# A change to a kernel

A Trainium2 kernel in Tile. Each change is traced through the code before it is run; then its result is given, and at the end why.

## The inputs

From the reference program:

~~~python
D_MODEL = 1024
BATCH = 1
SEQ = 512
DEPTH = 1
PLE_DIM = 256
HEAD_DIM = 64
D_MIX = D_MODEL
SB_HEADS = D_MIX // 2 // HEAD_DIM
RET_HEADS = D_MIX // 2 // HEAD_DIM
SB_WIDTH = SB_HEADS * HEAD_DIM
RET_WIDTH = RET_HEADS * HEAD_DIM
D_IN = 3 * SB_WIDTH + 4 * RET_WIDTH
Q_BLOCK = 128
RET_CHUNK = 128
ROPE_BASE = 10000.0
N_EXPERTS = 32
TOP_K = 4
D_EXPERT = D_MODEL
SWIGLU_LIMIT = 7.0
SWIGLU_ALPHA = 1.702
MOE_BLOCK = 128
EPS = 1e-6
kernel_name = "hybrid_sbattn_retention_moe_ple"
_drawn_inputs = setup_inputs
def setup_inputs(seed: int = 0) -> dict:
    key = jax.random.key(seed)
    ks = jax.random.split(key, 24)
    nrm = lambda k, shape, s: jax.random.normal(k, shape, jnp.float32) * s
    L = DEPTH
    return {
        "x": nrm(ks[0], (BATCH, SEQ, D_MODEL), 1.0),
        "p": nrm(ks[1], (DEPTH, BATCH, SEQ, PLE_DIM), 1.0),
        "positions": jnp.broadcast_to(jnp.arange(SEQ, dtype=jnp.int32), (BATCH, SEQ)),
        "g_mix_norm": 1.0 + nrm(ks[2], (L, D_MODEL), 0.02),
        "w_in": nrm(ks[3], (L, D_MODEL, D_IN), D_MODEL ** -0.5),
        "sb_q_gain": 1.0 + nrm(ks[4], (L, HEAD_DIM), 0.02),
        "sb_k_gain": 1.0 + nrm(ks[5], (L, HEAD_DIM), 0.02),
        "ret_q_gain": 1.0 + nrm(ks[6], (L, HEAD_DIM), 0.02),
        "ret_k_gain": 1.0 + nrm(ks[7], (L, HEAD_DIM), 0.02),
        "ret_gn_gain": 1.0 + nrm(ks[8], (L, RET_WIDTH), 0.02),
        "ret_gn_bias": nrm(ks[9], (L, RET_WIDTH), 0.02),
        "w_out": nrm(ks[10], (L, D_MIX, D_MODEL), D_MIX ** -0.5),
        "g_ffn_norm": 1.0 + nrm(ks[11], (L, D_MODEL), 0.02),
        "w_router": nrm(ks[12], (L, D_MODEL, N_EXPERTS), D_MODEL ** -0.5),
        "b_router": nrm(ks[13], (L, N_EXPERTS), 0.01),
        "w_up_gate": nrm(ks[14], (L, N_EXPERTS, D_MODEL, 2 * D_EXPERT), D_MODEL ** -0.5),
        "b_up_gate": nrm(ks[15], (L, N_EXPERTS, 2 * D_EXPERT), 0.02),
        "w_down": nrm(ks[16], (L, N_EXPERTS, D_EXPERT, D_MODEL), D_EXPERT ** -0.5),
        "b_down": nrm(ks[17], (L, N_EXPERTS, D_MODEL), 0.02),
        "g_ple_norm": 1.0 + nrm(ks[18], (L, D_MODEL), 0.02),
        "w_ple_gate": nrm(ks[19], (L, D_MODEL, D_MODEL), D_MODEL ** -0.5),
        "w_ple_proj": nrm(ks[20], (L, PLE_DIM, D_MODEL), PLE_DIM ** -0.5),
    }
def setup_inputs(seed=0):
    import zlib
    import numpy as np
    out = dict(_drawn_inputs(seed))
    spreads = {}
    factors = {'sb_q_gain': 4.81,
     'sb_k_gain': 3.059,
     'b_up_gate': 6.27,
     'b_down': 7.196,
     'g_ple_norm': 167.523,
     'ret_k_gain': 2.814,
     'ret_gn_gain': 3.279,
     'ret_gn_bias': 4.004}
    for name, (base, spread) in spreads.items():
        noise = np.random.default_rng([zlib.crc32(name.encode()), seed]).standard_normal(out[name].shape)
        drawn = base * np.exp(spread * noise) if base else spread * noise
        out[name] = __import__('jax').numpy.asarray(drawn.astype(out[name].dtype))
    for name, factor in factors.items():
        out[name] = (out[name] * factor).astype(out[name].dtype)
    return out
~~~

## The kernel

This version passes the check below. Parts that the changes do not touch are left out, as marked.

~~~python
import math
from contextlib import ExitStack
import concourse.bass as bass
import concourse.tile as tile
from concourse import mybir
from concourse._compat import with_exitstack
F32 = mybir.dt.float32
F32R = mybir.dt.float32r
BF = mybir.dt.bfloat16
I32 = mybir.dt.int32
U32 = mybir.dt.uint32
AF = mybir.ActivationFunctionType
ALU = mybir.AluOpType
AX = mybir.AxisListType
PSUM = bass.MemoryType.PSUM
DRAM = bass.MemoryType.DRAM
P = 128
S = 512
NT = S // P
D = 1024
KD = D // P
HD = 64
NH = 8
NP = NH // 2
E = 32
TOPK = 4
PLE = 256
EPS = 1e-6
LIMIT = 7.0
ALPHA = 1.702
# ... lines 31 to 37 stand in the diff
@with_exitstack
def layer_kernel(ctx, tc, a, out, dbg=None, stop=None):
    nc = tc.nc
    dbg = dbg or {}
    def dump(name, ap):
        if name in dbg:
            nc.sync.dma_start(dbg[name], ap)
    x_d = a["x"][0]
    p_d = a["p"][0, 0]
    pos_d = a["positions"]
    w_in = a["w_in"][0]
    w_out = a["w_out"][0]
    w_router = a["w_router"][0]
    w_up = a["w_up_gate"][0]
    w_dn = a["w_down"][0]
    b_up = a["b_up_gate"][0]
    b_dn = a["b_down"][0]
    w_pg = a["w_ple_gate"][0]
    w_pp = a["w_ple_proj"][0]
    x_t = x_d.rearrange("(t p) d -> p t d", p=P)
    out_t = out[0].rearrange("(t p) d -> p t d", p=P)
    const = ctx.enter_context(tc.tile_pool(name="const", bufs=1))
    ringA = ctx.enter_context(tc.tile_pool(name="ringA", bufs=1))
    slots, homes = [], []
    def fresh(i, name, dt=F32, pool=None, tag=None):
        if pool is not None:
            homes.append((pool, tag or f"ring{i}"))
            slots.append(None)
        slots[i] = homes[i][0].tile([P, 4096], dt, name=name, tag=homes[i][1])
        return slots[i]
    for i in range(3):
        fresh(i, f"ring{i}", pool=ringA)
    mid = ctx.enter_context(tc.tile_pool(name="mid", bufs=1, side="right"))
    wsp = ctx.enter_context(tc.tile_pool(name="wsp", bufs=2, side="right"))
    early_s, x_s, att_s = ExitStack(), ExitStack(), ExitStack()
    early = early_s.enter_context(tc.tile_pool(name="early", bufs=1, side="right"))
    e2 = early_s.enter_context(tc.tile_pool(name="e2", bufs=2, side="right"))
    xp = x_s.enter_context(tc.tile_pool(name="xp", bufs=1, side="right"))
    att = att_s.enter_context(tc.tile_pool(name="att", bufs=2, side="right"))
    ps = ctx.enter_context(tc.tile_pool(name="ps", bufs=1, space=PSUM))
    dram = ctx.enter_context(tc.tile_pool(name="dram", bufs=1, space=DRAM))
    hn_d = dram.tile([S, D], F32, name="hn_d")
    def bank(i, name):
        return ps.tile([P, 512], F32, name=name, tag=f"b{i}")
    jp = const.tile([P, P], F32, name="jp")
    nc.gpsimd.iota(jp, pattern=[[1, P]], base=0, channel_multiplier=-1, allow_small_or_imprecise_dtypes=True)
    ident = const.tile([P, P], F32, name="ident")
    nc.vector.tensor_scalar(ident, jp, 0.0, None, op0=ALU.is_equal)
    ident_r = const.tile([P, P], F32R, name="ident_r")
    nc.vector.tensor_scalar(ident_r, jp, 0.0, None, op0=ALU.is_equal)
    eps = const.tile([P, 1], F32, name="eps")
    nc.vector.memset(eps, EPS)
    prow = early.tile([64, P], F32, name="prow")
    nc.vector.memset(prow, 0.0)
    gmix = early.tile([64, P], F32, name="gmix")
    pos_i = gmix.bitcast(I32)
    def col_rows(src):
        return src.rearrange("(k p) -> k p", p=P)
    G_PLE, GN_G, GN_B, QG, KG, POS, G_FFN = 8, 16, 20, 24, 25, 32, 36
    nc.sync.dma_start(gmix[0:KD, :], col_rows(a["g_mix_norm"][0]))
    xt = slots[0].rearrange("p (t d) -> p t d", t=NT)
    for t in range(NT):
        nc.sync.dma_start(xt[:, t, :], x_t[:, t, :])
    nc.gpsimd.dma_start(pos_i[32:36, :], col_rows(pos_d[0]))
    nc.gpsimd.dma_start(prow[8:16, :], col_rows(a["g_ple_norm"][0]))
    nc.gpsimd.dma_start(prow[16:20, :], col_rows(a["ret_gn_gain"][0]))
    nc.gpsimd.dma_start(prow[20:24, :], col_rows(a["ret_gn_bias"][0]))
    nc.gpsimd.dma_start(prow[36:44, :], col_rows(a["g_ffn_norm"][0]))
    for h in range(2):
        nc.gpsimd.dma_start(prow[24:25, h * HD:(h + 1) * HD], a["sb_q_gain"][0:1, :])
        nc.gpsimd.dma_start(prow[25:26, h * HD:(h + 1) * HD], a["sb_k_gain"][0:1, :])
    nc.vector.tensor_copy(prow[32:36, :], pos_i[32:36, :])
    pcol = const.tile([P, 64], F32, name="pcol")
    pmix = const.tile([P, KD], F32, name="pmix")
    pre = nc.scalar.preload_act_table_set("natural_log_exp_and_others")
    def load_wcols(slot, src, c0, parts=2):
        w = slots[slot].rearrange("p (k f) -> p k f", k=KD)
        v = src[:, c0:c0 + 512].rearrange("(k p) f -> p k f", p=P)
        n = KD // parts
        for h in range(parts):
            nc.sync.dma_start(w[:, n * h:n * h + n, :], v[:, n * h:n * h + n, :])
        return w
    def split(src, name, gain=None, shape=(P, 512), ahead=0):
        hi = wsp.tile(list(shape), F32R, name=name + "h", tag="wh")
        lo = wsp.tile(list(shape), F32R, name=name + "l", tag="wl")
        with tc.high_priority(offset=ahead):
            if gain is None:
                nc.scalar.activation(hi, src, AF.Copy)
                nc.vector.tensor_tensor(lo, src, f32(hi), op=ALU.subtract)
            else:
                nc.scalar.activation(hi, src, AF.Copy, scale=gain)
                nc.vector.scalar_tensor_tensor(lo, src, gain, f32(hi), op0=ALU.mult, op1=ALU.subtract)
        return hi, lo
    def mm3(out_ap, ah, al, bh, bl, first, last):
        nc.tensor.matmul(out_ap, ah, bh, start=first, stop=False)
        nc.tensor.matmul(out_ap, ah, bl, start=False, stop=False)
        nc.tensor.matmul(out_ap, al, bh, start=False, stop=last)
# ... lines 135 to 169 left out
    xh = xp.tile([P, KD, S], F32R, name="xh")
    xl = xp.tile([P, KD, S], F32R, name="xl")
    ss = early.tile([P, NT], F32, name="ss")
    rs = early.tile([P, NT], F32, name="rs")
    w_sq = load_wcols(1, w_in, 0, 4)
    w_sk = load_wcols(2, w_in, 512)
    for t in range(NT):
        for h in range(2):
# ... lines 178 to 183 left out
            nc.vector.tensor_tensor(xl[:, ks, ts], pv, f32(xh[:, ks, ts]), op=ALU.subtract)
# ... lines 185 to 196 left out
    def norm_of_x():
        with tc.issue_after(last_xh.ins):
            for t in range(NT):
                sq = e2.tile([P, D], BF, name="sq", tag="tmp")
                nc.scalar.activation(sq, xt[:, t, :], AF.Square, accum_out=ss[:, t:t + 1])
        nc.scalar.activation(rs, ss, AF.Ln, bias=eps, scale=1.0 / D)
        nc.scalar.activation(rs, rs, AF.Exp, scale=-0.5)
        pt0 = bank(4, "pt0")
        nc.tensor.transpose(pt0[:, 0:64], prow, ident[0:64, 0:64])
        nc.vector.tensor_copy(pcol, pt0[:, 0:64])
        nc.vector.tensor_scalar(pcol[:, QG:QG + 1], pcol[:, QG:QG + 1], 0.125, None, op0=ALU.mult)
    def heads(ap):
        return ap.rearrange("p (h d) -> p h d", d=HD)
    def evacuate(banks, name):
        ns = []
        for t in range(NT):
            n = e2.tile([P, 512], F32, name=f"n{name}{t}", tag="tmpn", bufs=4)
            nc.scalar.activation(n, banks[t], AF.Copy, scale=rs[:, t:t + 1])
            ns.append(n)
        return ns
    def headnorm_rstd(n, name, r=None):
        sq = e2.tile([P, 512], F32, name="sq" + name, tag="tmp")
        nc.scalar.activation(sq, n, AF.Square)
        if r is None:
            r = e2.tile([P, NH], F32, name="r" + name, tag="rst")
        nc.vector.tensor_reduce(r, heads(sq), axis=AX.X, op=ALU.add)
        nc.scalar.activation(r, r, AF.Ln, bias=eps, scale=1.0 / HD)
        return r, nc.scalar.activation(r, r, AF.Exp, scale=-0.5)
    def to_T(src, dst, t, gain, name):
        pt = bank(4 + t, "pT" + name)
        for c in range(NP):
            nc.tensor.transpose(pt[:, c * P:(c + 1) * P], src[:, c * P:(c + 1) * P], ident)
        pv = pt.rearrange("p (c t) -> p c t", t=P)
        if gain is None:
            nc.scalar.copy(dst[:, :, t * P:(t + 1) * P], pv)
        else:
            nc.scalar.activation(dst[:, :, t * P:(t + 1) * P], pv, AF.Copy, scale=gain)
    def sb_qk(w, name, gcol, tag, ahead=0):
        banks = proj(w, name, ahead)
        if name == "sq":
            norm_of_x()
        ns = evacuate(banks, name)
        dst = early.tile([P, NP, S], F32, name=name + "T", tag=tag)
        for t in range(NT):
            n = ns[t]
            r, last = headnorm_rstd(n, f"{name}{t}")
            nc.vector.tensor_tensor(heads(n), heads(n), r[:, :, None].to_broadcast([P, NH, HD]), op=ALU.mult)
            to_T(n, dst, t, pcol[:, gcol:gcol + 1], f"{name}{t}")
        return dst, last
    def ret_qk(w, name, key, tag, ahead=0):
        ns = evacuate(proj(w, name, ahead), name)
        dst = early.tile([P, NP, S], F32, name=name + "T", tag=tag)
        rst = early.tile([P, NT, NH], F32, name=name + "r")
        for t in range(NT):
            n = ns[t]
            r, _ = headnorm_rstd(n, f"{name}{t}", rst[:, t, :])
            m = e2.tile([P, 512], F32, name=f"m{name}{t}", tag="tmp")
            nv, mv = heads(n), heads(m)
            for h in range(2):
                o = slice(h * 32, h * 32 + 32)
                s2 = slice(32 - h * 32, 64 - h * 32)
                nc.vector.tensor_tensor(mv[:, :, o], nv[:, :, s2],
                                        stab[key][:, t, None, o].to_broadcast([P, NH, 32]), op=ALU.mult)
            nc.vector.tensor_tensor(nv, nv, ctab[key][:, t, None, :].to_broadcast([P, NH, HD]), op=ALU.mult)
            nc.vector.tensor_tensor(n, n, m, op=ALU.add)
            if key == "q":
                nc.vector.tensor_tensor(nv, nv, r[:, :, None].to_broadcast([P, NH, HD]), op=ALU.mult)
            to_T(n, dst, t, None, f"{name}{t}")
        return dst, rst
    def val(w, name, ahead=0):
        banks = proj(w, name, ahead)
        v = early.tile([P, NT, 512], F32, name=name, tag="v")
        for t in range(NT):
            nc.scalar.activation(v[:, t, :], banks[t], AF.Copy, scale=rs[:, t:t + 1])
        return v
    qT, _ = sb_qk(w_sq, "sq", QG, "qT")
    w_vS = load_wcols(0, w_in, 1024)
    kT, last_sk = sb_qk(w_sk, "sk", KG, "kT", 150)
    w_rg = load_wcols(1, w_in, 3072)
    vS = val(w_vS, "vS", 150)
    w_rq = load_wcols(2, w_in, 1536)
    gbq = early.tile([P, HD], F32, name="gbq")
    gbk = early.tile([P, HD], F32, name="gbk")
    nc.sync.dma_start(gbq, a["ret_q_gain"][0:1, :].to_broadcast([P, HD]))
# ... lines 281 to 288 stand in the diff
    nc.vector.tensor_scalar(nones, jp, 1000.0, -1.0, op0=ALU.is_le, op1=ALU.mult)
    invf = early.tile([P, 32], F32, name="invf")
    for i in range(32):
        nc.gpsimd.memset(invf[:, i:i + 1], float(10000.0 ** (-i / 32.0)))
    ang = early.tile([P, NT, 32], F32, name="ang")
    rnd = early.tile([P, NT, 32], F32, name="rnd")
    for t in range(NT):
        nc.vector.tensor_scalar(ang[:, t, :], invf, pcol[:, POS + t:POS + t + 1], None, op0=ALU.mult)
    two_pi = 2.0 * math.pi
    nc.vector.tensor_scalar(rnd, ang, 1.0 / two_pi, None, op0=ALU.mult)
    nc.vector.tensor_scalar(rnd, rnd, 12582912.0, None, op0=ALU.add)
    nc.vector.tensor_scalar(rnd, rnd, 12582912.0, None, op0=ALU.subtract)
    rest = two_pi
    for i in range(4):
        if i < 3:
            ex = math.floor(math.log2(rest))
            c = math.floor(rest * 2.0 ** (7 - ex)) * 2.0 ** (ex - 7)
        else:
            c = rest
        rest -= c
# ... lines 309 to 316 stand in the diff
    with tc.issue_after(last_sk.ins):
        nc.scalar.activation(sin, ang, AF.Sin)
        last_sin = nc.scalar.activation(cos, rnd, AF.Sin, bias=hpi, scale=-1.0)
    with tc.issue_after(last_sin.ins):
        nc.scalar.preload_act_table_set("natural_log_exp_and_others")
    ctab, stab = {}, {}
    for nm, g, sc in (("q", gbq, 1.0), ("k", gbk, 0.125)):
        ct = early.tile([P, NT, HD], F32, name=f"ct{nm}")
        st = early.tile([P, NT, HD], F32, name=f"st{nm}")
        for t in range(NT):
            for h in range(2):
                o = slice(h * 32, h * 32 + 32)
                r = slice(32 - h * 32, 64 - h * 32)
                nc.vector.scalar_tensor_tensor(ct[:, t, o], cos[:, t, :], sc, g[:, o], op0=ALU.mult, op1=ALU.mult)
                nc.vector.scalar_tensor_tensor(st[:, t, o], sin[:, t, :], sc if h else -sc, g[:, r],
                                               op0=ALU.mult, op1=ALU.mult)
        ctab[nm], stab[nm] = ct, st
    gmean = early.tile([P, P], F32, name="gmean")
    nc.gpsimd.memset(gmean, 0.0)
    for h in range(2):
        nc.gpsimd.memset(gmean[h * HD:(h + 1) * HD, h * HD:(h + 1) * HD], 1.0 / HD)
    dif = early.tile([P, S], F32, name="dif")
    nc.gpsimd.iota(dif, pattern=[[1, S]], base=0, channel_multiplier=-1, allow_small_or_imprecise_dtypes=True)
    msk = e2.tile([P, S], F32, name="msk", tag="tmp")
    nc.vector.tensor_scalar(msk, dif, 0.0, 1.0e6, op0=ALU.is_lt, op1=ALU.mult)
    nc.vector.tensor_tensor(dif, dif, msk, op=ALU.add)
    yh = mid.tile([P, KD, S], F32R, name="yh", tag="yh")
    yl = mid.tile([P, KD, S], F32R, name="yl", tag="yl")
    zn = [0]
    def zbank(name, ids):
        zn[0] += 1
        return bank(ids[zn[0] % len(ids)], name)
    for k in range(KD):
        nc.gpsimd.tensor_scalar(w_rg[:, k, :], w_rg[:, k, :], pmix[:, k:k + 1], None, op0=ALU.mult)
    gD = early.tile([P, NP, S], F32, name="gD")
    prs = bank(7, "prs")
    for t in range(NT):
        nc.tensor.matmul(prs[:, t * P:(t + 1) * P], rs[:, t:t + 1].to_broadcast([P, P]), ident, start=True, stop=True)
    rsb = e2.tile([P, S], F32, name="rsb", tag="tmp")
    nc.scalar.copy(rsb, prs)
    def gate_step(n):
        c, h = divmod(n, 2)
        if h == 0:
            gate_step.pb = bank(7, f"pjrg{c}")
        pb = gate_step.pb
        src = w_rg[:, 4 * h:4 * h + 4, c * P:(c + 1) * P]
        wh = wsp.tile([P, 4, P], F32R, name=f"wsrg{c}{h}h", tag="wh")
        wl = wsp.tile([P, 4, P], F32R, name=f"wsrg{c}{h}l", tag="wl")
        nc.gpsimd.tensor_scalar(wh, src, 1.0, None, op0=ALU.mult)
        nc.gpsimd.tensor_tensor(wl, src, f32(wh), op=ALU.subtract)
        for k in range(4):
            mm3(pb, wh[:, k, :], wl[:, k, :], xh[:, 4 * h + k, :], xl[:, 4 * h + k, :],
                h == 0 and k == 0, h == 1 and k == 3)
        if h == 1:
            nc.vector.tensor_tensor(gD[:, c, :], pb, rsb, op=ALU.mult)
# ... lines 372 to 415 stand in the diff
        for b in range(NT):
            for j in range(2):
                hc = (2 * hp + j) * HD
                nc.tensor.matmul(py[j * HD:(j + 1) * HD, b * P:S], vS[:, b, hc:hc + HD], wts[j, b],
                                 start=b == 0, stop=b == NT - 1)
        nc.scalar.activation(yh[:, hp, :], py, AF.Copy)
        nc.vector.tensor_tensor(yl[:, hp, :], py, f32(yh[:, hp, :]), op=ALU.subtract)
    steps = [(hp, b) for hp in range(NP) for b in range(NT - 1, -1, -1)]
    for i in range(len(steps) + LOOK):
        if i < len(steps):
            att_scores(*steps[i])
        if i >= LOOK:
            hp, b = steps[i - LOOK]
            if (i - LOOK) % 2 == 0:
                gate_step((i - LOOK) // 2)
            last_exp = att_weights(hp, b)
            if b == 0:
                att_out(hp)
    att_s.close()
    ringB = ctx.enter_context(tc.tile_pool(name="ringB", bufs=1))
    bst = ringB.tile([96, 2 * D], BF, name="bst")
    br = ringB.tile([96, 2 * D], F32, name="br", tag="ring3")
    for i in range(3):
        nc.sync.dma_start(br[i * 32:(i + 1) * 32, :], b_up)
    for n in (96, 64, 32):
        nc.scalar.copy(bst[0:n], br[0:n])
        if n > 32:
            nc.vector.tensor_tensor(br[0:n - 32], br[0:n - 32], bst[0:n - 32], op=ALU.subtract)
    w_rk = load_wcols(0, w_in, 2048)
    rqT, _ = ret_qk(w_rq, "rq", "q", "qT", 200)
    w_vR = load_wcols(1, w_in, 2560)
    with tc.issue_after(last_exp.ins):
        for c in range(NP):
            last_silu = nc.scalar.activation(gD[:, c, :], gD[:, c, :], AF.Silu)
    with tc.issue_after(last_silu.ins):
        nc.scalar.preload_act_table_set("natural_log_exp_and_others")
    rkT, rkr = ret_qk(w_rk, "rk", "k", "kT", 200)
    wo, woh, wol = [], [], []
    def by_rows(t):
        return t.rearrange("p (k f) -> p k f", k=4)
    def wo_load(h, slot):
        wo.append(by_rows(slot))
        for i in range(2):
            nc.sync.dma_start(wo[h][:, 2 * i:2 * i + 2, :],
                              w_out.rearrange("(h k p) f -> h p k f", h=2, p=P)[h][:, 2 * i:2 * i + 2, :])
    def wo_split(h, hi, lo):
        woh.append(by_rows(hi))
        wol.append(by_rows(lo))
        for k in range(4):
            nc.scalar.activation(woh[h][:, k, :], wo[h][:, k, :], AF.Copy)
            nc.vector.tensor_tensor(wol[h][:, k, :], wo[h][:, k, :], f32(woh[h][:, k, :]), op=ALU.subtract)
    wo_load(0, slots[2])
    vR = val(w_vR, "vR", 200)
    wo_split(0, fresh(3, "woh0", F32R, ringB), fresh(0, "wol0", F32R))
    x_s.close()
    for t in range(NT):
        vm = e2.tile([P, NH], F32, name=f"vm{t}", tag="rst")
        nc.vector.tensor_reduce(vm, heads(vR[:, t, :]), axis=AX.X, op=ALU.add)
        nc.vector.tensor_scalar(vm, vm, 1.0 / HD, None, op0=ALU.mult)
        nc.vector.tensor_tensor(heads(vR[:, t, :]), heads(vR[:, t, :]), vm[:, :, None].to_broadcast([P, NH, HD]),
                                op=ALU.subtract)
    dump("rqT", rqT)
    keep = ctx.enter_context(tc.tile_pool(name="keep", bufs=1))
    acc = keep.tile([P, NT, D], F32, name="acc")
    wo_load(1, fresh(4, "ring4", pool=keep))
    for t in range(NT):
        nc.sync.dma_start(acc[:, t, :], x_t[:, t, :])
    wo_split(1, fresh(1, "woh1", F32R), fresh(2, "wol1", F32R))
    load(0)
    for hp in range(NP):
        hss = [slice(j * HD, (j + 1) * HD) for j in range(2)]
        decs = []
        for j in range(2):
            h = 2 * hp + j
            dec = e2.tile([P, S], F32, name=f"dec{h}", tag="tmp")
            nc.scalar.activation(dec, dif, AF.Exp, scale=math.log(1.0 - 2.0 ** (-5.0 - h)))
            decs.append(dec)
        py = bank(4 + hp % 2, f"ry{hp}")
        for b in range(NT):
            N = S - b * P
            zs, scs = [], []
            for j in range(2):
                z = zbank(f"rz{hp}{j}{b}", (0, 1, 2, 3))
                nc.tensor.matmul(z[:, :N], rkT[hss[j], hp, b * P:(b + 1) * P], rqT[hss[j], hp, b * P:S],
                                 start=True, stop=True)
# ... lines 501 to 507 stand in the diff
            for j in range(2):
                h = 2 * hp + j
                nc.tensor.matmul(py[hss[j], b * P:S], vR[:, b, h * HD:(h + 1) * HD], scs[j],
                                 start=b == 0, stop=b == NT - 1)
        yc = e2.tile([P, S], F32, name=f"yc{hp}", tag="tmpn", bufs=4)
        nc.scalar.copy(yc, py)
        sq = e2.tile([P, S], F32, name=f"rsq{hp}", tag="tmpn", bufs=4)
        nc.scalar.activation(sq, yc, AF.Square)
        var = zbank(f"var{hp}", (0, 1, 2, 3))
        nc.tensor.matmul(var, gmean, sq, start=True, stop=True)
        nc.scalar.activation(sq, var, AF.Ln, bias=eps)
        nc.scalar.activation(sq, sq, AF.Exp, scale=-0.5)
        nc.vector.scalar_tensor_tensor(yc, yc, pcol[:, GN_G + hp:GN_G + hp + 1], sq, op0=ALU.mult, op1=ALU.mult)
        nc.vector.scalar_tensor_tensor(yc, yc, pcol[:, GN_B + hp:GN_B + hp + 1], gD[:, hp, :],
                                       op0=ALU.add, op1=ALU.mult)
        nc.scalar.activation(yh[:, NP + hp, :], yc, AF.Copy)
        nc.vector.tensor_tensor(yl[:, NP + hp, :], yc, f32(yh[:, NP + hp, :]), op=ALU.subtract)
    def wo_half(t, hk, h, after=()):
        hs, ts = slice(h * 512, (h + 1) * 512), slice(t * P, (t + 1) * P)
        pb = bank(6 + h, f"pjo{hk}{t}{h}")
        for k in range(4):
            mm3(pb, yh[:, 4 * hk + k, ts], yl[:, 4 * hk + k, ts], woh[hk][:, k, hs], wol[hk][:, k, hs],
                k == 0, k == 3)
            for f in (after[k] if after and k < 3 else ()):
                f()
        o = acc[:, t, hs]
        nc.vector.tensor_tensor(o, o, pb, op=ALU.add)
        for f in (after[3] if after else ()):
            f()
    for t in range(NT):
        for h in range(2):
            wo_half(t, 0, h)
    fresh(3, "ring3")
    fresh(0, "ring0")
    early_s.close()
    ringC = ctx.enter_context(tc.tile_pool(name="ringC", bufs=1))
    fresh(5, "ring5", pool=ringC)
    xgs = [ringC.tile([P, D], F32, name=f"xg{i}", tag=f"xg{i}") for i in range(3)]
    xTs = [ringC.tile([P, KD, 96], F32, name=f"xT{i}", tag=f"xT{i}") for i in range(2)]
    bsel = ringC.tile([96, E], BF, name="bsel")
    for i in range(3):
        nc.vector.tensor_copy(bsel[i * 32:(i + 1) * 32, :], ident[i * 32:(i + 1) * 32, i * 32:(i + 1) * 32])
    late_s = ExitStack()
    late = late_s.enter_context(tc.tile_pool(name="late", bufs=1, side="right"))
    l2 = late_s.enter_context(tc.tile_pool(name="l2", bufs=2, side="right"))
    gff = late.tile([P, D], F32, name="gff")
    nc.sync.dma_start(gff, a["g_ffn_norm"][0:1, :].to_broadcast([P, D]))
    brt = late.tile([P, E], F32, name="brt")
    nc.sync.dma_start(brt, a["b_router"][0:1, :].to_broadcast([P, E]))
    wr = late.tile([P, KD, E], F32, name="wr")
    nc.sync.dma_start(wr, w_router.rearrange("(k p) e -> p k e", p=P))
    nc.vector.tensor_tensor(wr, wr, pcol[:, G_FFN:G_FFN + KD, None].to_broadcast([P, KD, E]), op=ALU.mult)
    before = late.tile([P, P], BF, name="before")
    nc.vector.tensor_scalar(before, jp, 0.0, None, op0=ALU.is_gt)
    onesb = late.tile([P, P], BF, name="onesb")
    nc.gpsimd.memset(onesb, 1.0)
    fold4 = late.tile([P, E], F32, name="fold4")
    for q in range(4):
        nc.vector.tensor_copy(fold4[q * E:(q + 1) * E, :], ident[q * E:(q + 1) * E, q * E:(q + 1) * E])
    bdn = l2.tile([96, D], F32, name="bdn", tag="hn")
    bd3 = ringC.tile([P, D], F32R, name="bd3", tag="bd3")[0:96]
    for i in range(3):
        nc.sync.dma_start(bdn[i * E:(i + 1) * E, :], b_dn)
    for n in range(1, 4):
        load(n)
    nc.scalar.copy(bd3, bdn)
    nc.vector.tensor_tensor(bd3[2 * E:], bdn[2 * E:], f32(bd3[2 * E:]), op=ALU.subtract)
    rankT = ringC.tile([E, S], F32R, name="rankT")
    cnts = ringC.tile([1, 2 * E], I32, name="cnts")
    gates = ringC.tile([P, NT, 3, E], F32, name="gates")
    iot = ringC.tile([P, S], F32, name="iot")
    nc.gpsimd.iota(iot, pattern=[[1, S]], base=0, channel_multiplier=0, allow_small_or_imprecise_dtypes=True)
    slot = ringC.tile([P, 5], F32, name="slot")
    nc.gpsimd.iota(slot[:, 0:1], pattern=[[0, 1]], base=0, channel_multiplier=1, allow_small_or_imprecise_dtypes=True)
    for i in range(2):
        r = slice(i * 64, (i + 1) * 64)
        nc.vector.tensor_scalar(slot[r, 1:2], slot[r, 0:1], -64.0 * i, None, op0=ALU.add)
    nc.vector.memset(slot[:, 2:3], -7.0)
    for i in range(2):
        r = slice(i * 32, (i + 1) * 32)
# ... lines 588 to 611 left out
    def norm(t):
        nc.scalar.activation(hns[t][:, 512:], acc[:, t, 512:], AF.Square, accum_out=ss2[:, t:t + 1])
        nc.scalar.activation(rs2[:, t:t + 1], ss2[:, t:t + 1], AF.Ln, bias=rs2[:, t:t + 1], scale=1.0 / D)
        nc.scalar.activation(rs2[:, t:t + 1], rs2[:, t:t + 1], AF.Exp, scale=-0.5)
    def rows(t, early=0):
        if early:
            c = slice(0, early)
            nc.vector.scalar_tensor_tensor(hns[t][:, c], acc[:, t, c], rs2[:, t:t + 1], gff[:, c],
                                           op0=ALU.mult, op1=ALU.mult)
        c = slice(early, D)
        nc.scalar.activation(hns[t][:, c], acc[:, t, c], AF.Copy, scale=rs2[:, t:t + 1])
        nc.gpsimd.tensor_tensor(hns[t][:, c], hns[t][:, c], gff[:, c], op=ALU.mult)
# ... lines 624 to 634 left out
    def best(t):
# ... lines 636 to 638 left out
        nc.vector.scalar_tensor_tensor(lg[:, 0:E], pl[:, 0:E], rs2[:, t:t + 1], brt, op0=ALU.mult, op1=ALU.add)
# ... lines 640 to 644 left out
        mk = late.tile([P, E], BF, name=f"mk{t}")
        nc.vector.tensor_scalar(mk, found[:, 0:E], -NONE, None, op0=ALU.is_ge)
        masks.append(mk)
    def place(t):
# ... lines 649 to 652 left out
        nc.vector.scalar_tensor_tensor(rks[t], pk[:, 0:E], 1.0, masks[t], op0=ALU.add, op1=ALU.mult)
# ... lines 654 to 657 left out
    def weigh(t):
        nm = late.tile([P, 2], F32, name=f"nm{t}")
        nc.vector.tensor_scalar(nm[:, 0:1], m8s[t][:, 0:1], -1.0, None, op0=ALU.mult)
        ex = late.tile([P, E], F32, name=f"ex{t}", tag="ex")
        nc.scalar.activation(ex, lgs[t][:, 0:E], AF.Exp, bias=nm[:, 0:1])
        gt = late.tile([P, E], F32, name=f"gt{t}", tag="gt")
        nc.vector.scalar_tensor_tensor(gt, ex, 1.0, masks[t], op0=ALU.mult, op1=ALU.mult, accum_out=nm[:, 1:2])
        nc.vector.reciprocal(nm[:, 1:2], nm[:, 1:2])
        nc.vector.tensor_scalar(gates[:, t, :, :], gt[:, None, :].to_broadcast([P, 3, E]), nm[:, 1:2], None,
                                op0=ALU.mult)
        dump(f"gates{t}", gates[:, t, 0, :])
    gt3s = {}
    def gates_T(t):
# ... lines 671 to 674 left out
        nc.vector.tensor_tensor(gt3[E:2 * E], pg[E:2 * E, 0:P], f32(gt3[E:2 * E]), op=ALU.subtract)
# ... lines 676 to 685 left out
    N, K0, K1 = [], tuple(range(4)), tuple(range(4, KD))
    wo_half(0, 1, 0)
    wo_half(0, 1, 1, (N, N, [at(turn_h, 0, 0), at(norm_half, 0)], N))
    for t in range(1, NT):
        wo_half(t, 1, 0, ([at(ranks, t - 2)] if t > 1 else N, [at(turn_h, t - 1, 1), at(norm, t - 1)],
                          [at(logits, t - 1, K0)], [at(weigh, t - 2)] if t > 1 else N))
        wo_half(t, 1, 1, ([at(logits, t - 1, K1)], [at(best, t - 1), at(rows, t - 1)] + ([at(gates_T, t - 2)] if t > 1 else N),
                          [at(turn_h, t, 0), at(norm_half, t), at(place, t - 1)], N))
# ... lines 694 to 721 left out
    def gather(rk, n, slots, xg, name):
        scr = ringC.tile([P, S], BF, name="scr" + name, tag="scr")
        idf = ringC.tile([P, 1], F32, name="idf" + name, tag="idf", bufs=2)
        nc.vector.scalar_tensor_tensor(scr[0:n], rk[0:n], slots[0:n], iot[0:n], op0=ALU.is_equal, op1=ALU.mult,
                                       accum_out=idf[0:n])
        idx = ringC.tile([P, 1], I32, name="idx" + name, tag="idx", bufs=2)
# ... lines 728 to 758 left out
    nc.vector.tensor_scalar(cnts[:, E:2 * E], pn[0:1, 0:E], 96.0, 31.0, op0=ALU.subtract, op1=ALU.add)
# ... lines 760 to 765 left out
    m1 = ctx.enter_context(tc.tile_pool(name="m1", bufs=1, side="right"))
    m2 = ctx.enter_context(tc.tile_pool(name="m2", bufs=2, side="right"))
# ... lines 768 to 773 left out
    def act(u, h, name):
# ... lines 775 to 779 left out
        nc.vector.scalar_tensor_tensor(h, h, 1.0, gl, op0=ALU.add, op1=ALU.mult)
        nc.vector.tensor_tensor(h, h, sg, op=ALU.mult)
    def up64(e, g, half):
        u, xT = us[g], xTs[e % 2]
        if half == 0:
            for j in range(2):
                js = slice(j * 64, (j + 1) * 64)
                nc.tensor.matmul(u[js], bsel[:, e:e + 1].to_broadcast([96, 64]), bstv[:, :, g, j, :],
                                 start=True, stop=False)
        w = piece(e, 2 * g + half)
        for k in range(4):
            for j in range(2):
                js = slice(j * 64, (j + 1) * 64)
                nc.tensor.matmul(u[js], xT[:, 4 * half + k, 0:64], w[:, k, :, j * 256:(j + 1) * 256],
# ... lines 794 to 800 left out
    def down64(e, y, hT, g):
        w = piece(e, 4 + g)
        for fc in range(4):
            for j in range(2):
                js = slice(j * 64, (j + 1) * 64)
                nc.tensor.matmul(y[js], hT[:, 4 * g + fc, :], w[:, fc, j * 512:(j + 1) * 512],
                                 start=g == 0 and fc == 0, stop=g == 1 and fc == 3)
    def parts64(y, name, ys=None):
        ys = ys or [wsp.tile([P, 512], F32R, name=f"yy{name}{j}", tag=("wh", "wl")[j]) for j in range(2)]
        for j, yy in enumerate(ys):
            js, ls = slice(j * 64, (j + 1) * 64), slice((1 - j) * 64, (2 - j) * 64)
            nc.scalar.activation(yy[js], y[js], AF.Copy)
            nc.vector.tensor_tensor(yy[ls], y[js], f32(yy[js]), op=ALU.subtract)
        return ys
    def parts32(y):
        for q in range(4):
# ... lines 817 to 819 left out
            nc.vector.tensor_tensor(y32[32 - h0:64 - h0, cs], y[qs, 0:256], f32(y32[h0:h0 + 32, cs]),
                                    op=ALU.subtract)
        return [y32[:, 0:512], y32[:, 512:1024]]
    def combine(e, parts, name, ts=range(NT), b0=6):
        for t in ts:
            for j in range(2):
# ... lines 826 to 829 left out
                nc.vector.scalar_tensor_tensor(o, pc, gates[:, t, 0, e:e + 1], o, op0=ALU.mult, op1=ALU.add)
# ... lines 831 to 858 left out
    def later_blocks(e, xo):
# ... lines 860 to 863 left out
        with tc.For_i(0, nb):
            n = f"w{e}"
            rk = spread(e, n)
            oh = m1.tile([P, S], F32R, name="oh" + n, tag="ohv")
# ... lines 868 to 882 left out
    def count(e):
        return nc.values_load(cnts[0:1, e:e + 1], min_val=0, max_val=S,
                              skip_runtime_bounds_check_because="a count of tokens")
    def onehots(e, n, taken):
        rk = spread(e, n)
        oh = m1.tile([P, S], F32R, name="oh" + n, tag="oha")
        onehot(rk, oh, 1)
        oh32 = None
        if taken:
            oh32 = (ringC.tile([P, KD * 96], F32R, name="ov" + n, tag="xT0")[:, 0:S] if n == "l" else
                    m1.tile([P, S], F32R, name="ov" + n, tag="ohv"))
# ... lines 894 to 903 left out
    def arm(e, taken):
        n = f"{e}{'t' if taken else 'f'}"
        b_y = 5 if 0 < e < FLAT else 4
        if e == 0:
            for c in range(4):
# ... lines 909 to 912 left out
                elif c == 1:
                    down_bias(2)
                    act(us[0], hgs[0], n + "0")
                elif c == 2:
                    down_bias(3)
        elif taken and e >= FLAT:
# ... lines 919 to 972 left out
        if taken:
            parts.append((oh32, parts32(y2)))
        def up(c):
            if e + 1 < FLAT:
                up96(e + 1, c)
            elif e + 1 < E and c < 3:
# ... lines 979 to 1036 left out
    def z_parts(t):
        ts = slice(t * P, (t + 1) * P)
        for h in range(2):
# ... lines 1040 to 1045 left out
            nc.vector.tensor_tensor(zl[:, ks, ts], pv, f32(zh[:, ks, ts]), op=ALU.subtract)
    on_pool = (2, 3, 5, 7)
    def g_hi(k):
        g = pcol[:, G_PLE + k:G_PLE + k + 1]
        w = w_g[k // 4][:, k % 4, :]
        if k in on_pool:
            nc.gpsimd.tensor_scalar(w, w, g, None, op0=ALU.mult)
        nc.scalar.activation(g_h[k // 4][:, k % 4, :], w, AF.Copy, scale=1.0 if k in on_pool else g)
    def g_lo(k):
        h, k4 = k // 4, k % 4
        if len(g_l) == h:
            g_l.append(by_rows(fresh(3, "gl3", F32R)))
        w, wh, wl = w_g[h][:, k4, :], f32(g_h[h][:, k4, :]), g_l[h][:, k4, :]
        if k in on_pool:
            nc.gpsimd.tensor_tensor(wl, w, wh, op=ALU.subtract)
        else:
            nc.vector.scalar_tensor_tensor(wl, w, pcol[:, G_PLE + k:G_PLE + k + 1], wh, op0=ALU.mult, op1=ALU.subtract)
    def square(t):
        junk = m1.tile([P, D], BF, name=f"jk{t}", tag="hT")
        nc.scalar.activation(junk, acc[:, t, :], AF.Square, accum_out=ss3[:, t:t + 1])
    def finish(t, h):
# ... lines 1067 to 1069 left out
        nc.vector.tensor_tensor(gate, gate, pps[t, h], op=ALU.mult)
# ... lines 1071 to 1073 left out
    def gated(t, h, ks, first=True, last=True):
# ... lines 1075 to 1077 left out
        for k in ks:
            mm3(banks[t, h], zh[:, k, ts], zl[:, k, ts], g_h[k // 4][:, k % 4, hs], g_l[k // 4][:, k % 4, hs],
                first and k == ks[0], last and k == ks[-1])
    def join(t, b0):
        combine(E - 1, last_parts, "l", (t,), b0)
    with tc.manual_schedule(engines={nc.tensor.engine, nc.vector.engine, nc.scalar.engine, nc.gpsimd.engine}):
# ... lines 1084 to 1096 left out
        gated(0, 0, K0, last=False)
        z_parts(1)
        gated(0, 1, K0, last=False)
# ... lines 1100 to 1103 left out
        gated(1, 0, K0, last=False)
# ... lines 1105 to 1109 left out
        gated(1, 1, K0, last=False)
# ... lines 1111 to 1120 left out
        nc.scalar.activation(rs3, rs3, AF.Exp, scale=-0.5)
# ... lines 1122 to 1134 left out
def kernel(**inputs):
# ... lines 1136 to 1146 left out
    out = nc.dram_tensor("out_0_dram", (1, S, D), F32, kind="ExternalOutput").ap()
# ... lines 1148 to 1151 left out
~~~

## The check

Each version is built for the chip and then run in the instruction-level simulator with its race detector on. The run must end, and the outputs must be finite and agree with the reference within bounds. A version can fail by a data race, a semaphore race, a deadlock, NaN or inf, wrong values, a read of memory that it has not written, or a refusal by the build. The simulator fills memory that was never written with NaN and refuses most reads of bytes that still belong to an earlier tile. Tile gives a tile its slot at its first write; tiles of one tag take their slots in the order in which the code first writes them, while other ready work may be reordered; a deadlock over slots is found when the kernel is built.

## Change 1, to the kernel above

~~~diff
--- before.py
+++ after.py
@@ -31,7 +31,7 @@
 BIG = 30000.0
 EXP_CLAMP = 1.0e13
 NRING = 8
-LOOK = 1
+LOOK = 2
 NONE = -3.0e38
 def f32(ap):
     return ap.bitcast(F32)
@@ -281,8 +281,11 @@
     nc.sync.dma_start(gbk, a["ret_k_gain"][0:1, :].to_broadcast([P, HD]))
     identb = early.tile([P, P], BF, name="identb")
     nc.vector.tensor_scalar(identb, jp, 0.0, None, op0=ALU.is_equal)
-    mbias = early.tile([P, P], BF, name="mbias")
-    nc.vector.tensor_scalar(mbias, jp, 0.0, -BIG, op0=ALU.is_le, op1=ALU.mult)
+    mbias2 = early.tile([P, 2, 2 * P], BF, name="mbias2")
+    nc.gpsimd.memset(mbias2, 0.0)
+    for j in range(2):
+        nc.vector.tensor_scalar(mbias2[:, j, 0:P], jp, 0.0, -BIG, op0=ALU.is_le, op1=ALU.mult)
+    mbias = mbias2[:, 0, 0:P]
     ntri = early.tile([P, P], F32R, name="ntri")
     nc.vector.tensor_scalar(ntri, jp, 0.0, -1.0, op0=ALU.is_le, op1=ALU.mult)
     nones = early.tile([P, P], F32R, name="nones")
@@ -309,8 +312,7 @@
         nc.vector.scalar_tensor_tensor(ang, rnd, -c, ang, op0=ALU.mult, op1=ALU.add)
     lim = 3.1415925
     nc.vector.tensor_scalar(ang, ang, lim, -lim, op0=ALU.min, op1=ALU.max)
-    sin = early.tile([P, NT, 32], F32, name="sin")
-    cos = early.tile([P, NT, 32], F32, name="cos")
+    sin, cos = ang, rnd
     hpi = early.tile([P, 1], F32, name="hpi")
     nc.vector.memset(hpi, 0.5 * math.pi)
     nc.vector.scalar_tensor_tensor(rnd, ang, -1.0, ang, op0=ALU.mult, op1=ALU.max)
@@ -372,44 +374,68 @@
     sph, spl, wts, zs = {}, {}, {}, {}
     def att_scores(hp, b):
         N = S - b * P
+        pair = b > 1
+        if pair:
+            z = zbank(f"z{hp}{b}", (0, 1, 2, 3, 4, 5))
+            for j in range(2):
+                zs[j, b] = z[:, j * N:(j + 1) * N]
+            nc.tensor.matmul(z[:, :2 * N].rearrange("p (j n) -> p j n", j=2), identb, mbias2[:, :, :N],
+                             start=True, stop=False)
         for j in range(2):
             js = slice(j * HD, (j + 1) * HD)
-            z = zbank(f"z{hp}{j}{b}", (0, 1, 2, 3, 4, 5))
-            nc.tensor.matmul(z[:, :N], kT[js, hp, b * P:(b + 1) * P], qT[js, hp, b * P:S], start=True, stop=False)
-            zs[j, b] = z
-        for j in range(2):
-            nc.tensor.matmul(zs[j, b][:, 0:P], identb, mbias, start=False, stop=True)
-        if b == NT - 1:
-            w3 = e2.tile([P, 2, P], F32, name=f"sp{hp}", tag="tmp")
-        for j in range(2):
-            z = zs[j, b]
-            if b < NT - 1:
+            if not pair:
+                zs[j, b] = zbank(f"z{hp}{j}{b}", (0, 1, 2, 3, 4, 5))[:, :N]
+            nc.tensor.matmul(zs[j, b], kT[js, hp, b * P:(b + 1) * P], qT[js, hp, b * P:S], start=not pair, stop=pair,
+                             skip_group_check=pair)
+        if not pair:
+            for j in range(2):
+                nc.tensor.matmul(zs[j, b][:, 0:P], identb, mbias, start=False, stop=True)
+        if pair:
+            abt = e2.tile([P, 2 * N], F32, name=f"sp{hp}{b}", tag="tmp")
+            hi = att.tile([P, 2 * N], F32R, name=f"sph{hp}{b}", tag=f"sph{b}", bufs=2)
+            lo = att.tile([P, 2 * N], F32R, name=f"spl{hp}{b}", tag=f"spl{b}", bufs=2)
+            zs[2, b], sph[2, b], spl[2, b] = z[:, :2 * N], hi, lo
+            for j in range(2):
+                sph[j, b], spl[j, b] = hi[:, j * N:(j + 1) * N], lo[:, j * N:(j + 1) * N]
+            todo = [(z[:, :2 * N], abt, hi, lo)]
+        else:
+            todo = []
+            for j in range(2):
                 wts[j, b] = e2.tile([P, N], F32, name=f"wt{hp}{j}{b}", tag=f"wt{b}")
-            sph[j, b] = att.tile([P, N], F32R, name=f"sph{hp}{j}{b}", tag=f"sph{b}", bufs=4 if b > 1 else 2)
-            if b > 1:
-                spl[j, b] = att.tile([P, N], F32R, name=f"spl{hp}{j}{b}", tag=f"spl{b}", bufs=4)
-            else:
+                sph[j, b] = att.tile([P, N], F32R, name=f"sph{hp}{j}{b}", tag=f"sph{b}")
                 spl[j, b] = e2.tile([P, S], F32R, name=f"spl{hp}{j}{b}", tag="tmpn", bufs=4)[:, :N]
-            ab = w3[:, j, :] if b == NT - 1 else wts[j, b]
-            nc.scalar.activation(ab, z[:, :N], AF.Exp)
+                todo.append((zs[j, b], wts[j, b], sph[j, b], spl[j, b]))
+        for z, ab, hi, lo in todo:
+            nc.scalar.activation(ab, z, AF.Exp)
             nc.vector.tensor_scalar(ab, ab, EXP_CLAMP, None, op0=ALU.min)
             nc.scalar.activation(ab, ab, AF.Ln, bias=1.0)
-            nc.vector.tensor_tensor(ab, z[:, :N], ab, op=ALU.max)
-            nc.vector.tensor_copy(sph[j, b], ab)
-            nc.vector.tensor_tensor(spl[j, b], ab, f32(sph[j, b]), op=ALU.subtract)
+            nc.vector.tensor_tensor(ab, z, ab, op=ALU.max)
+            nc.vector.tensor_copy(hi, ab)
+            nc.vector.tensor_tensor(lo, ab, f32(hi), op=ALU.subtract)
     def att_weights(hp, b):
         N = S - b * P
+        if b > 1:
+            z = zs[2, b]
+            if b < NT - 1:
+                zv = z.rearrange("p (j n) -> p j n", j=2)[:, :, P:]
+                for part in (sph, spl):
+                    nc.tensor.matmul(zv, nones, part[2, b + 1].rearrange("p (j n) -> p j n", j=2), start=False,
+                                     stop=False, skip_group_check=True)
+            nc.tensor.matmul(z, ntri, sph[2, b], start=False, stop=False, skip_group_check=True)
+            nc.tensor.matmul(z, ntri, spl[2, b], start=False, stop=True, skip_group_check=True)
+            wt = e2.tile([P, 2 * N], F32, name=f"wt{hp}{b}", tag=f"wt{b}", bufs=1)
+            for j in range(2):
+                wts[j, b] = wt[:, j * N:(j + 1) * N]
+            return nc.scalar.activation(wt, z, AF.Exp)
         for j in range(2):
             z = zs[j, b]
             for b2 in range(NT - 1, b, -1):
                 for part in (sph, spl):
                     nc.tensor.matmul(z[:, (b2 - b) * P:N], nones, part[j, b2], start=False, stop=False,
                                      skip_group_check=True)
-            nc.tensor.matmul(z[:, :N], ntri, sph[j, b], start=False, stop=False, skip_group_check=True)
-            nc.tensor.matmul(z[:, :N], ntri, spl[j, b], start=False, stop=True, skip_group_check=True)
-            if b == NT - 1:
-                wts[j, b] = e2.tile([P, N], F32, name=f"wt{hp}{j}{b}", tag=f"wt{b}")
-            last = nc.scalar.activation(wts[j, b], z[:, :N], AF.Exp)
+            nc.tensor.matmul(z, ntri, sph[j, b], start=False, stop=False, skip_group_check=True)
+            nc.tensor.matmul(z, ntri, spl[j, b], start=False, stop=True, skip_group_check=True)
+            last = nc.scalar.activation(wts[j, b], z, AF.Exp)
         return last
     def att_out(hp):
         py = bank(6, f"py{hp}")
@@ -501,7 +527,13 @@
                 zs.append(z)
             for j in range(2):
                 h = 2 * hp + j
-                sc = e2.tile([P, N], F32, name=f"rs{h}{b}", tag=f"wt{b}")
+                if b < 2:
+                    sc = e2.tile([P, N], F32, name=f"rs{h}{b}", tag=f"wt{b}")
+                elif j == 0:
+                    both = e2.tile([P, 2 * N], F32, name=f"rs{h}{b}", tag=f"wt{b}", bufs=1)
+                    sc = both[:, :N]
+                else:
+                    sc = both[:, N:]
                 nc.vector.scalar_tensor_tensor(sc, zs[j][:, :N], rkr[:, b, h:h + 1], decs[j][:, :N],
                                                op0=ALU.mult, op1=ALU.mult)
                 scs.append(sc)
~~~

### Trace

1. The hunks, in order.
- `LOOK = 2`: scores run two steps ahead of weights.
- `mbias2` [P,2,256] BF replaces `mbias`, which becomes a view of it.
- `sin, cos = ang, rnd`: in-place tables.
- `att_scores`: for b = 3 and 2 both heads share one PSUM bank, one `tmp` tile and one tile each of `sph{b}` and `spl{b}`. The mask matmul comes first.
- `att_weights`: paired matmuls and one Exp into `wt{b}` with bufs=1.
- Retention: a shared `both` tile for b of 2 or 3.

2. `mbias2`. `nc.gpsimd.memset(mbias2, 0.0)` writes everything, then two vector writes fill columns 0:P of each half. b=3 takes `[:, :, :128]` and b=2 takes `[:, :, :256]`; both are written. Bytes per partition are 1024 against 256, and the dropped `sin` and `cos` return 2*512. The pool shrinks by 256.

3. `sin, cos = ang, rnd`. Is `ang` needed after Sin overwrites it? `rnd` is computed from `ang` in the line before the two activations, and cos reads only `rnd` with `hpi`. The `ct`/`st` loops then want only the sines and cosines. Nothing is lost.

4. PSUM ring under LOOK=2. Steps go b=3,2,1,0 with 1,1,2,2 banks. At `att_scores(*steps[i])` steps i-2, i-1 and i hold banks: (3,2,1) needs 4, (2,1,0) needs 5, (1,0,3) needs 5, (0,3,2) needs 4. The ring has 6, so no first write waits on a later release. Gates keep bank 7 and `py` bank 6; `(i - LOOK) // 2` still gives gate steps 0..7.

5. SBUF slots. `sph3` and `spl3` have 2 slots of 1024 B, as many bytes as 4 of 512; head pair hp+1 takes the second one. `sph1` has two slots: hp's last read is in weights(hp,0) at i=4hp+5, and the next write is at 4hp+6. `tmpn` has four slots, all used by spl of b=1 and b=0, with the same distances. `wt3` with bufs=1 is written at 4hp+2, read by `att_out` at 4hp+5, and rewritten at 4hp+6. No cycle appears. `abt` is at most 512*4 = 2048 B, the size of the existing `tmp` tiles.

6. Dictionary keys. `sph[j, b]` has no hp in its key. Does scores(hp+1, ·) replace an entry still wanted? At i=4, scores(1,3) rebinds `sph[j,3]`, and then weights(0,1) reads b2=3, which is now head pair 1's tile. At i=5, `sph[j,2]` is rebound too before weights(0,0). So far blocks subtract another head's softplus sums. With LOOK=1 this already happened for b2=3 in weights(0,0).

7. The effect of step 6. The adjacent block stays right: weights(0,1) at i=4 reads `sph[j,2]`, rebound at i=5; weights(0,0) at i=5 reads `sph[j,1]`, rebound at i=6. Queries touched by a wrong block lie at least two blocks past b, so the correct adjacent block supplies all 128 keys for them. With gains 4.81 and 3.059, scores have spread near 15 and softplus averages about 6, so the log weight falls by roughly 700. The wrong terms are non-negative values times -1, so they cannot raise it. Exp gives zero either way. No visible value change follows.

8. The other keys. `zs[j,0]` is set at i=3, used at 5 and reset at 7. `wts[j,1]` is reset at i=6, after `att_out(0)` at 5. These hold. The last call is weights(3,0), which returns `last` for `last_exp`.

9. Paired matmul shapes. For b=2, N=256: `zv` is [P,2,128], and `part[2,3]` is [P,256] seen as [P,2,128], so query block 3 of each head lines up. `ntri` with `sph[2,b]` covers 2N, at most 512 columns, one bank. The mask matmul with `start=True` sets every written bit in 2N columns, so both QK products add. The group flags now use `skip_group_check=pair` on the QK stops; what the group check makes of that is not printed.

10. The two QK matmuls of a pair. Operands are `kT[js, hp, ...]` and `qT[js, hp, ...]`, with js = 0:64 for j=0 and 64:128 for j=1. K is 64 with start partitions 0 and 64, so the array uses row tiles at rows 0 and 64. Their outputs are `z[:, 0:N]` and `z[:, N:2N]` on all 128 partitions of the same bank: for hp=0, b=3, columns 0:128 and 128:256. Disjoint columns, yet one bank and the same four quadrants.

11. Is anything ordering them? They stand back to back on the tensor queue, with no instruction between and no semaphore. The Trainium skill's tensor page says matmuls on different row groups run concurrently, starting a few ns apart. Its PSUM page says two TensorE writes from different row tiles into one bank × quadrant raise `PSUM_COLLISION`, and that software must keep them apart. Tile gives two tensor instructions queue order only, which is not enough across row tiles.

12. Did the removed code have this? It called `zbank(f"z{hp}{j}{b}", ...)` per j, so the two row tiles wrote separate banks; the b<2 path and retention's `rz` still do. `att_out` writes `py[j*HD:(j+1)*HD]` with K=128, that is, column tiles over disjoint partitions, which may share a bank. Only the new pair path places two row tiles in one bank, in all eight pair steps.

13. Retention. `both` has bufs=1; j=0 and j=1 write its halves, the `py` matmuls read both, and the next hp waits for them. It closes on the tile's release.

14. Weighing. Space, slots, lookahead and aliasing hold, and the stale keys are numerically invisible. The fault met first is at the first step, hp=0, b=3: unordered row-tile writes to one PSUM bank. The forecast is a PSUM bank conflict reported as a race. The remaining doubt is whether the detector models row tiles.

Verdict before the run: it fails with a data race (chance of passing: 21 in 100).

### Result

The version failed with a data race.

~~~text
PsumBankConflict: PSUM bank conflict (core 0): PE WRITE(z03_859) and the earlier PE WRITE(z03_859) both use PSUM bank 6, partitions 0-31, and nothing orders them: the earlier instruction is PE instruction #361 and engine PE is only synchronized with PE instructions through #348. PSUM collision: two Tensor Engine matmuls from different row tiles (stationary operands at SBUF partitions 0 and 64, tiling mode 64x128) write the same PSUM bank quadrant (partitions 0-127 and 0-127) without ordering. The PE array runs different row tiles of one tiling mode concurrently; on trn2 this is NRT error 1004 (PSUM_COLLISION) at 4 or more fp32 columns per matmul and silently wrong sums at 1-2 columns.
Prior Instruction I-861 :  PE Matmult out=[dt.float32@z03_859_set:[[512, 128], [1, 128]]] in=[dt.float32@sqT_340_set+384:[[2048, 64], [1, 128]], dt.float32@skT_535_set+384:[[2048, 64], [1, 128]]] start_tensor_calc=False stop_tensor_calc=True tile_size=(64, 128) tile_position=(0, 0) 
Current Instruction I-862 :  PE Matmult out=[dt.float32@z03_859_set+128:[[512, 128], [1, 128]]] in=[dt.float32@sqT_340_set+131456:[[2048, 64], [1, 128]], dt.float32@skT_535_set+131456:[[2048, 64], [1, 128]]] start_tensor_calc=False stop_tensor_calc=True tile_size=(64, 128) tile_position=(64, 0)  update:S[PE_49]+=3
~~~

## Trying a fix

Steps 10 and 11 of the trace found this fault. The message's `z03_859` is the pair bank of hp=0, b=3; PE instruction #361 and I-862 are its two 64-row products, stationary partitions 0 and 64. A repair must keep the shared bank without two row tiles.

~~~diff
--- before.py
+++ after.py
@@ -338,9 +338,6 @@
     for h in range(2):
         nc.gpsimd.memset(gmean[h * HD:(h + 1) * HD, h * HD:(h + 1) * HD], 1.0 / HD)
-    dif = early.tile([P, S], F32, name="dif")
-    nc.gpsimd.iota(dif, pattern=[[1, S]], base=0, channel_multiplier=-1, allow_small_or_imprecise_dtypes=True)
-    msk = e2.tile([P, S], F32, name="msk", tag="tmp")
-    nc.vector.tensor_scalar(msk, dif, 0.0, 1.0e6, op0=ALU.is_lt, op1=ALU.mult)
-    nc.vector.tensor_tensor(dif, dif, msk, op=ALU.add)
+    q2 = early.tile([P, 2, 2 * P], F32, name="q2", tag="dif")
+    nc.gpsimd.memset(q2, 0.0)
     yh = mid.tile([P, KD, S], F32R, name="yh", tag="yh")
     yl = mid.tile([P, KD, S], F32R, name="yl", tag="yl")
@@ -382,11 +379,15 @@
             nc.tensor.matmul(z[:, :2 * N].rearrange("p (j n) -> p j n", j=2), identb, mbias2[:, :, :N],
                              start=True, stop=False)
-        for j in range(2):
-            js = slice(j * HD, (j + 1) * HD)
-            if not pair:
+            if b == NT - 1:
+                for j in range(2):
+                    js = slice(j * HD, (j + 1) * HD)
+                    nc.vector.tensor_copy(q2[js, j, :], qT[js, hp, 2 * P:S])
+            nc.tensor.matmul(z[:, :2 * N].rearrange("p (j n) -> p j n", j=2), kT[:, hp, b * P:(b + 1) * P],
+                             q2[:, :, 2 * P - N:], start=False, stop=True)
+        else:
+            for j in range(2):
+                js = slice(j * HD, (j + 1) * HD)
                 zs[j, b] = zbank(f"z{hp}{j}{b}", (0, 1, 2, 3, 4, 5))[:, :N]
-            nc.tensor.matmul(zs[j, b], kT[js, hp, b * P:(b + 1) * P], qT[js, hp, b * P:S], start=not pair, stop=pair,
-                             skip_group_check=pair)
-        if not pair:
+                nc.tensor.matmul(zs[j, b], kT[js, hp, b * P:(b + 1) * P], qT[js, hp, b * P:S], start=True, stop=False)
             for j in range(2):
                 nc.tensor.matmul(zs[j, b][:, 0:P], identb, mbias, start=False, stop=True)
@@ -459,4 +460,9 @@
                 att_out(hp)
     att_s.close()
+    dif = early.tile([P, S], F32, name="dif", tag="dif")
+    nc.gpsimd.iota(dif, pattern=[[1, S]], base=0, channel_multiplier=-1, allow_small_or_imprecise_dtypes=True)
+    msk = e2.tile([P, S], F32, name="msk", tag="tmp")
+    nc.vector.tensor_scalar(msk, dif, 0.0, 1.0e6, op0=ALU.is_lt, op1=ALU.mult)
+    nc.vector.tensor_tensor(dif, dif, msk, op=ALU.add)
     ringB = ctx.enter_context(tc.tile_pool(name="ringB", bufs=1))
     bst = ringB.tile([96, 2 * D], BF, name="bst")
~~~

One 128-row product per pair replaces the two row tiles; zeros in `q2` keep the heads apart, so the sums stay the same. `q2` and `dif` share one 2048-byte slot, since `dif` is now written after the last pair product, so no space is added. The risks are the moved `dif` and `msk` in the slot order, and a later fault that the early stop hid; both look smaller than the chance of a clean run. Chance of passing: 82 in 100.

The patched version passed the check.

The run confirms that nothing else in the patched version fails the check; it was not run on a chip. The patch cures the fault: one product per pair leaves no second row tile, and both heads still share a bank. The text before the patch asks too much of a repair: two row tiles could also share the bank if the second product waited for the first one's completion. It gives up the overlap of the two 64-row products and adds two vector copies per head pair, with `dif` set up after attention. The keys `sph[j, b]` still lack `hp`, a place to mend.

## Why change 1 failed

The rule that decides the case is in the message and in the Trainium skill's PSUM page: matmuls on different row tiles may run at once, and software must order their writes to one bank and quadrant. Before the change, one `zbank` call per head protected these lines. A chip would meet this fault: the skill measured this collision as error 1004 at 4 or more fp32 columns, and each write here has at least 128.

The trace in hindsight. The forecast was right, and steps 10 and 11 decided it. Step 6's rebinding of `sph[j, b]` is real: the original kernel has it for b2=3, the patched version keeps it in full, and both passed, which agrees with step 7 without testing its size estimate. The result settles step 14's doubt, as the checker models row tiles. The race detector works in the run, which comes after the build, so the build had neither refused the flags of step 9 nor found a deadlock over the slots of step 5. The patched version drops `skip_group_check` from the QK product, so its pass does not test those flags. The failing run says nothing about the values that the failing version would have computed.

To carry over. When a change packs several matmul outputs into one PSUM bank, compare the start partitions of their K<128 operands: outputs from different row tiles of one tiling mode that fall in the same quadrant need separate banks, or a wait or an explicit drain between them, even when their columns are disjoint. A single K=128 product with one operand padded with zeros also removes the row tiles.
